# A change to a kernel

A Trainium2 kernel in Tile for eight cores. Each change is traced through the code before it is run; then its result is given, and at the end why.

## The inputs

From the reference program:

~~~python
D_MODEL = 1024
BATCH = 1
SEQ = 4096
DEPTH = 1
D_MIX = D_MODEL
D_POOL = D_MIX // 2
D_CONV = D_MIX - D_POOL
POOL_WINDOWS = (2, 4, 8, 16)
N_POOL_GROUPS = len(POOL_WINDOWS)
POOL_GROUP_W = D_POOL // N_POOL_GROUPS
CONV_WIDTH = 31
N_CONV_GROUPS = 8
LN_EPS = 1e-5
DEEPNORM_ALPHA = (2.0 * DEPTH) ** 0.25
DEEPNORM_BETA = (8.0 * DEPTH) ** -0.25
IN_SPLITS = (D_POOL, D_POOL, 2 * D_CONV, D_CONV)
D_IN = sum(IN_SPLITS)
kernel_name = "hybrid_pool_conformer_conv_adaln_deepnorm"
_first_inputs = setup_float32
_narrow_inputs = setup_float32
~~~

The reference program's inputs, by name, type and shape, before any split over the cores:

~~~text
x: bfloat16 [1, 4096, 1024]
c: bfloat16 [1, 1024]
w_ada: bfloat16 [1024, 3072]
b_ada: bfloat16 [3072]
w_in: bfloat16 [1024, 2560]
b_in: bfloat16 [2560]
w_pool: bfloat16 [4, 128, 128]
b_pool: bfloat16 [4, 128]
ls_pool: bfloat16 [512]
w_dw: bfloat16 [31, 1, 512]
b_dw: bfloat16 [512]
ln_conv_g: bfloat16 [512]
ln_conv_b: bfloat16 [512]
w_pw: bfloat16 [512, 512]
b_pw: bfloat16 [512]
w_out: bfloat16 [1024, 1024]
b_out: bfloat16 [1024]
ln_post_g: bfloat16 [1024]
ln_post_b: bfloat16 [1024]
~~~

## The kernel

This version passes the check below. Lines that stand in the diff are not repeated here, as marked.

~~~python
import numpy as np
import concourse.bass as bass
import concourse.tile as tile
from concourse import mybir
from concourse.libnrt import ArmIdentity, get_dma_mask_from_physical
F32 = mybir.dt.float32
BF16 = mybir.dt.bfloat16
ACTF = mybir.ActivationFunctionType
OP = mybir.AluOpType
ET = mybir.EngineType
D = 1024
T = 512
HALO = 32
# ... lines 14 to 20 stand in the diff
        "b_ada": (("core_a", "core_b", "hbm"),),
    }
def kernel(tc, ins, outs):
    nc = tc.nc
    out = outs[0]
    x = ins["x"][0]
    with (
# ... lines 28 to 45 stand in the diff
    for t in range(4):
        xx = cp.tile([128, D], BF16, name=f"x{t}")
# ... lines 48 to 55 stand in the diff
        for g in range(4):
            w = 2 << g
            for t in range(16):
                tab[r, 1 + g * 16 + t] = (1.0 / min(t + 1, w)) if r == 0 else 1.0 / w
# ... lines 60 to 176 stand in the diff
        nc.vector.tensor_scalar(out=gcol[:], in0=idf[:], scalar1=mflat[:, 16 + b : 17 + b], scalar2=1.0 / ALPHA, op0=OP.mult, op1=OP.mult)
# ... lines 178 to 379 stand in the diff
~~~

## The check

Each version is built for the chip and then run in the instruction-level simulator with its race detector on. The run must end, and the outputs must be finite and agree with the reference within bounds. A version can fail by a data race, a semaphore race, a deadlock, NaN or inf, wrong values, a read of memory that it has not written, or a refusal by the build. The simulator fills memory that was never written with NaN and refuses most reads of bytes that still belong to an earlier tile. Tile gives a tile its slot at its first write; tiles of one tag take their slots in the order in which the code first writes them, while other ready work may be reordered; a deadlock over slots is found when the kernel is built. The race detector takes semaphore waits and drains, with what follows from them, as order. Queue order serves between TensorE's matmuls and transposes, except in the row-tile case below; on another engine it does not order a compute instruction's write after an earlier compute instruction's read, whatever the distance. It also counts as data races, when nothing orders them, two engines on one PSUM bank and 32-partition quadrant, reads included; two matmuls from different row tiles of one tiling mode into one bank and quadrant; and two Pool instructions in which different Q7 cores both read or both write the same 16 partitions, the cores being counted from each operand's start partition. A wait on an engine's compute instruction covers its earlier compute instructions. Most reads of SBUF or PSUM bytes last written under another tensor's name are refused, padding included.

## Change 1, to the kernel above

~~~diff
--- before.py
+++ after.py
@@ -14,7 +14,6 @@
 EPS = 1e-5
 ALPHA = 2.0 ** 0.25
 GROUPS = [list(range(8))]
-CHUNKS = [(0, 256), (256, 256)]
 def input_shard_spec():
     return {
         "w_ada": (None, ("core_a", "core_b", "hbm")),
@@ -28,18 +27,20 @@
         tc.sbuf_pool(name="const", bufs=1) as cp,
         tc.sbuf_pool(name="work", bufs=2) as wp,
         tc.sbuf_pool(name="big", bufs=1) as bp,
-        tc.sbuf_pool(name="stack", bufs=4) as stp,
+        tc.sbuf_pool(name="stack", bufs=2) as stp,
         tc.sbuf_pool(name="small", bufs=4) as sp,
         tc.tile_pool(name="acc", bufs=4, space=bass.MemoryType.PSUM) as pp,
         tc.tile_pool(name="outp", bufs=2, space=bass.MemoryType.PSUM) as op_pool,
     ):
-        _body(tc, nc, ins, x, out, cp, wp, bp, stp, sp, pp, op_pool)
-def _body(tc, nc, ins, x, out, cp, wp, bp, stp, sp, pp, op_pool):
-    pid = nc.sync.partition_id()
-    gath = cp.tile([128, 4, 8, D], BF16, name="gath")
-    crow = cp.tile([16, 128], BF16, name="crow")
-    nc.scalar.dma_start(out=crow[0:8, :], in_=ins["c"][0].rearrange("(b q) -> b q", q=128))
-    nc.scalar.dma_start(out=crow[8:11, :], in_=ins["b_ada"][:].rearrange("(b q) -> b q", q=128))
+        pid = nc.sync.partition_id()
+        with tc.manual_schedule():
+            _body(tc, nc, ins, x, out, pid, cp, wp, bp, stp, sp, pp, op_pool)
+def _body(tc, nc, ins, x, out, pid, cp, wp, bp, stp, sp, pp, op_pool):
+    gath = cp.tile([128, 4, 7, D], BF16, name="gath")
+    crow = cp.tile([8, 128], BF16, name="crow")
+    nc.scalar.dma_start(out=crow[:], in_=ins["c"][0].rearrange("(b q) -> b q", q=128))
+    brow = cp.tile([3, 128], BF16, name="brow")
+    nc.scalar.dma_start(out=brow[:], in_=ins["b_ada"][:].rearrange("(b q) -> b q", q=128))
     wada = gath[:, 0, 1:4, :].rearrange("p a d -> p (a d)").rearrange("p (k n) -> p k n", k=8)
     nc.sync.dma_start(out=wada, in_=ins["w_ada"][:, :].rearrange("(k p) n -> p k n", p=128))
     xt = []
@@ -48,8 +49,32 @@
         xt.append(xx)
     xh = gath[0:HALO, 0, 6, :]
     nc.sync.dma_start(out=xh, in_=x.rearrange("(r t) d -> r t d", r=8)[bass.ds((pid + 7) % 8, 1), T - HALO : T, :].rearrange("o t d -> (o t) d"))
-    for t in range(4):
+    for t in range(2):
         nc.sync.dma_start(out=xt[t][:], in_=x[bass.ds(pid * T + t * 128, 128), :])
+    idb = cp.tile([128, 128], BF16, name="idb")
+    nc.gpsimd.memset(idb[:], 0.0)
+    nc.gpsimd.affine_select(out=idb[:], in_=idb[:], compare_op=OP.not_equal, fill=1.0, base=0, pattern=[[-1, 128]], channel_multiplier=1)
+    wdwr = gath[0:31, 1, 3, 0:512]
+    nc.gpsimd.dma_start(out=wdwr, in_=ins["w_dw"][:, 0, :])
+    vrow = cp.tile([64, 128], BF16, name="vrow")
+    offs = {}
+    o = 0
+    for nm, n in (("b_in", 20), ("b_dw", 4), ("b_pool", 4), ("ln_conv_g", 4), ("ln_conv_b", 4), ("b_pw", 4), ("ls_pool", 4)):
+        src = ins[nm]
+        src = src[:, :] if nm == "b_pool" else src[:].rearrange("(b q) -> b q", q=128)
+        nc.gpsimd.dma_start(out=vrow[o : o + n, :], in_=src)
+        offs[nm] = o
+        o += n
+    NV = o
+    rev = cp.tile([31, 32], BF16, name="rev")
+    nc.gpsimd.memset(rev[:], 0.0)
+    nc.gpsimd.affine_select(out=rev[:], in_=rev[:], compare_op=OP.not_equal, fill=0.5, base=-30, pattern=[[1, 32]], channel_multiplier=1)
+    win = cp.tile([128, 8, 2560], BF16, name="win")
+    wind = ins["w_in"][:, :].rearrange("(k p) n -> p k n", p=128)
+    def load_win(c0, cn):
+        nc.sync.dma_start(out=win[:, :, c0 : c0 + cn], in_=wind[:, :, c0 : c0 + cn])
+    load_win(1536, 256)
+    load_win(1024, 256)
     tab = np.zeros((8, 1 + 4 * 16), np.float32)
     for r in range(8):
         tab[r, 0] = 0.0 if r == 0 else 1.0
@@ -60,117 +85,345 @@
     tabd = nc.inline_tensor(tab, name="core_tab")
     ctab = cp.tile([128, 65], F32, name="ctab")
     nc.sync.dma_start(out=ctab[:], in_=tabd[bass.ds(pid, 1), :].rearrange("o n -> (o n)").partition_broadcast(128))
-    vrow = cp.tile([64, 128], BF16, name="vrow")
-    offs = {}
-    o = 0
-    for nm, n in (("b_in", 20), ("b_pool", 4), ("b_dw", 4), ("ln_conv_g", 4), ("ln_conv_b", 4), ("b_pw", 4), ("ls_pool", 4)):
-        src = ins[nm]
-        src = src[:, :] if nm == "b_pool" else src[:].rearrange("(b q) -> b q", q=128)
-        nc.scalar.dma_start(out=vrow[o : o + n, :], in_=src)
-        offs[nm] = o
-        o += n
-    NV = o
-    wdwr = gath[0:31, 1, 3, 0:512]
-    nc.scalar.dma_start(out=wdwr, in_=ins["w_dw"][:, 0, :])
-    win = cp.tile([128, 8, 2560], BF16, name="win")
-    wind = ins["w_in"][:, :].rearrange("(k p) n -> p k n", p=128)
-    for c0, cn in ((1024, 256), (1536, 256), (1280, 256), (1792, 256), (0, 512), (512, 512), (2048, 512)):
-        nc.sync.dma_start(out=win[:, :, c0 : c0 + cn], in_=wind[:, :, c0 : c0 + cn])
+    load_win(1792, 256)
+    load_win(1280, 256)
+    for t in range(2, 4):
+        nc.sync.dma_start(out=xt[t][:], in_=x[bass.ds(pid * T + t * 128, 128), :])
+    load_win(0, 512)
+    load_win(512, 512)
+    load_win(2048, 512)
     wpool = cp.tile([128, 4, 128], BF16, name="wpool")
     nc.sync.dma_start(out=wpool[:], in_=ins["w_pool"][:, :, :].rearrange("g c d -> c g d"))
     wpw = cp.tile([128, 4, 512], BF16, name="wpw")
     nc.sync.dma_start(out=wpw[:], in_=ins["w_pw"][:, :].rearrange("(k p) n -> p k n", p=128))
-    wout = cp.tile([128, 8, D], BF16, name="wout")
-    nc.sync.dma_start(out=wout[:], in_=ins["w_out"][:, :].rearrange("(k p) n -> p k n", p=128))
-    bcast = {}
-    for nm in ("ln_post_g", "ln_post_b"):
-        b = cp.tile([128, D], BF16, name=f"bc_{nm}")
-        nc.sync.dma_start(out=b[:], in_=ins[nm][:].partition_broadcast(128))
-        bcast[nm] = b
     bout = cp.tile([1, D], BF16, name="bout")
     nc.sync.dma_start(out=bout[:], in_=ins["b_out"][:].unsqueeze(0))
-    idf = cp.tile([128, 128], F32, name="idf")
-    nc.gpsimd.memset(idf[:], 0.0)
-    nc.gpsimd.affine_select(out=idf[:], in_=idf[:], compare_op=OP.not_equal, fill=1.0, base=0, pattern=[[-1, 128]], channel_multiplier=1)
-    idb = cp.tile([128, 128], BF16, name="idb")
-    nc.vector.tensor_copy(out=idb[:], in_=idf[:])
+    wout = cp.tile([128, 8, D], BF16, name="wout")
+    bcast = {}
+    nhalf = cp.tile([128, 8], F32, name="nhalf")
+    nc.vector.memset(nhalf[:], -0.5)
+    warm = cp.tile([128, 1], F32, name="warm")
+    nc.scalar.activation(out=warm[:], in_=nhalf[:, 0:1], func=ACTF.Silu)
     onesf = cp.tile([128, 128], F32, name="onesf")
     nc.vector.memset(onesf[:], 1.0)
     onecol = cp.tile([128, 1], BF16, name="onecol")
     nc.vector.memset(onecol[:], 1.0 / 512.0)
     onerow = cp.tile([1, 128], BF16, name="onerow")
     nc.vector.memset(onerow[:], 1.0)
-    nhalf = cp.tile([128, 8], F32, name="nhalf")
-    nc.vector.memset(nhalf[:], -0.5)
-    rev = cp.tile([31, 32], BF16, name="rev")
-    nc.gpsimd.memset(rev[:], 0.0)
-    nc.gpsimd.affine_select(out=rev[:], in_=rev[:], compare_op=OP.not_equal, fill=0.5, base=-30, pattern=[[1, 32]], channel_multiplier=1)
+    mv = cp.tile([128, 5, 2], F32, name="mv")
+    nc.vector.memset(mv[:], 1.0)
+    idf = cp.tile([128, 128], F32, name="idf")
+    nc.vector.tensor_copy(out=idf[:], in_=idb[:])
     i32 = cp.tile([128, 32], BF16, name="i32")
     nc.vector.tensor_add(i32[:], idb[:, 0:32], idb[:, 32:64])
     nc.vector.tensor_add(i32[:], i32[:], idb[:, 64:96])
     nc.vector.tensor_add(i32[:], i32[:], idb[:, 96:128])
-    ctp = pp.tile([128, 16], BF16, name="ctp", tag="acc")
-    nc.tensor.transpose(ctp[:, 0:11], crow[0:11, :], idb[0:11, 0:11])
+    ctp = op_pool.tile([128, 16], BF16, name="ctp", tag="outp")
+    nc.tensor.transpose(ctp[:, 0:8], crow[:], idb[0:8, 0:8])
     csil = cp.tile([128, 8], BF16, name="csil")
     nc.scalar.activation(out=csil[:], in_=ctp[:, 0:8], func=ACTF.Silu)
-    bada = cp.tile([128, 3], F32, name="bada")
-    nc.vector.tensor_copy(out=bada[:], in_=ctp[:, 8:11])
-    mps = pp.tile([128, 3], F32, name="mps", tag="acc")
-    for j in range(3):
-        for k in range(8):
-            nc.tensor.matmul(mps[:, j : j + 1], lhsT=wada[:, k, 128 * j : 128 * j + 128], rhs=csil[:, k : k + 1], start=(k == 0), stop=(k == 7))
+    mps = op_pool.tile([128, 3], F32, name="mps", tag="outp")
+    nc.tensor.matmul(mps[:], lhsT=brow[:], rhs=idb[0:3, 0:3], start=True, stop=False)
+    for k in range(8):
+        for j in range(3):
+            nc.tensor.matmul(mps[:, j : j + 1], lhsT=wada[:, k, 128 * j : 128 * j + 128], rhs=csil[:, k : k + 1], start=False, stop=(k == 7))
     mloc = cp.tile([128, 3], F32, name="mloc")
-    nc.vector.tensor_add(mloc[:], mps[:], bada[:])
+    nc.scalar.copy(out=mloc[:], in_=mps[:])
+    wdrep = gath[0:31, 0, 4:6, :].rearrange("p a d -> p (a d)").rearrange("p (g j c) -> p g j c", g=16, j=4)
+    for j in range(4):
+        nc.vector.tensor_copy(out=wdrep[:, :, j, :], in_=wdwr.rearrange("i (g c) -> i g c", c=32))
     mall = cp.tile([128, 8, 3], F32, name="mall")
+    stats = cp.tile([128, 5, 2, 6], F32, name="stats")
+    rs = cp.tile([128, 5], F32, name="rs")
+    ve = cp.tile([128, 5], F32, name="ve")
+    xnh = gath[0:HALO, 0, 5, :]
+    xn = [gath[:, 0, 0, :], gath[:, 1, 0, :], gath[:, 2, 0, :], gath[:, 3, 0, :]]
+    def ln_stats(i):
+        src, n = (xh, HALO) if i == 0 else (xt[i - 1][:], 128)
+        for h in range(2):
+            nc.vector.bn_stats(out=stats[0:n, i, h, :], in_=src[:, 512 * h : 512 * h + 512])
+        nc.vector.bn_aggr(out=mv[0:n, i, :], in_=stats[0:n, i, :, :].rearrange("p a b -> p (a b)"))
+    def ln_rstd(i0, i1):
+        nc.vector.tensor_scalar(out=ve[:, i0:i1], in0=mv[:, i0:i1, 1], scalar1=EPS, scalar2=None, op0=OP.add)
+        nc.gpsimd.tensor_tensor(out=rs[:, i0:i1], in0=ve[:, i0:i1], in1=nhalf[:, 0 : i1 - i0], op=OP.pow)
+    def ln_norm(i):
+        src, y, n = (xh, xnh, HALO) if i == 0 else (xt[i - 1][:], xn[i - 1], 128)
+        nc.vector.tensor_scalar(out=y, in0=src, scalar1=mv[0:n, i, 0:1], scalar2=rs[0:n, i : i + 1], op0=OP.subtract, op1=OP.mult)
     with tc.collective(replica_groups=GROUPS, shared_outs=[mall[:]], sems=1) as cc:
         (recv,) = cc.sems
         inc = cc.remote_dma_broadcast_einops(mall[:], mloc[:], remote_sem=recv, repeat="R p f -> S p R f")
         cc.wait_inc(recv, inc, acquire=[mall[:]])
+    s2 = cp.tile([128, 2], F32, name="s2")
+    dump = gath[:, 2, 1, :]
+    nc.scalar.activation(out=dump, in_=xt[1][:], func=ACTF.Identity, accum_out=s2[:, 0:1])
+    dump2 = gath[:, 2, 2, :]
+    nc.scalar.activation(out=dump2, in_=xt[1][:], func=ACTF.Square, accum_out=s2[:, 1:2])
+    ln_stats(0)
+    ln_stats(1)
+    nc.vector.tensor_scalar(out=mv[:, 2, 0:1], in0=s2[:, 0:1], scalar1=1.0 / D, scalar2=None, op0=OP.mult)
+    msq = cp.tile([128, 1], F32, name="msq")
+    nc.vector.tensor_mul(msq[:], mv[:, 2, 0:1], mv[:, 2, 0:1])
+    nc.vector.scalar_tensor_tensor(out=msq[:], in0=s2[:, 1:2], scalar=1.0 / D, in1=msq[:], op0=OP.mult, op1=OP.subtract)
+    nc.vector.tensor_scalar(out=mv[:, 2, 1:2], in0=msq[:], scalar1=0.0, scalar2=None, op0=OP.max)
+    ln_rstd(0, 3)
+    for i in range(3):
+        ln_norm(i)
+    vps = op_pool.tile([128, 64], BF16, name="vps", tag="outp")
+    nc.tensor.transpose(vps[:, 0:NV], vrow[0:NV, :], idb[0:NV, 0:NV])
+    vcol = cp.tile([128, 64], F32, name="vcol")
+    nc.scalar.copy(out=vcol[:, 0:NV], in_=vps[:, 0:NV])
+    def vec(nm, b):
+        return vcol[:, offs[nm] + b : offs[nm] + b + 1]
+    hbias = cp.tile([128, 4], F32, name="hbias")
+    nc.scalar.mul(hbias[:], vcol[:, 12:16], 0.5)
+    wdps = op_pool.tile([128, 16, 32], F32, name="wdps", tag="outp")
+    for bg in range(16):
+        nc.tensor.matmul(wdps[:, bg, :], lhsT=wdrep[:, bg, :, :].rearrange("i j c -> i (j c)"), rhs=rev[:], start=True, stop=True)
     mflat = mall[:].rearrange("p r f -> p (r f)")
     shift = mflat[:, 0:8]
     scale1 = cp.tile([128, 8], F32, name="scale1")
     nc.vector.tensor_scalar(out=scale1[:], in0=mflat[:, 8:16], scalar1=1.0, scalar2=None, op0=OP.add)
-    vps = pp.tile([128, 64], BF16, name="vps", tag="acc")
-    nc.tensor.transpose(vps[:, 0:NV], vrow[0:NV, :], idb[0:NV, 0:NV])
-    vcol = cp.tile([128, 64], F32, name="vcol")
-    nc.vector.tensor_copy(out=vcol[:, 0:NV], in_=vps[:, 0:NV])
-    def vec(nm, b):
-        return vcol[:, offs[nm] + b : offs[nm] + b + 1]
-    hbias = cp.tile([128, 4], F32, name="hbias")
-    nc.vector.tensor_scalar(out=hbias[:], in0=vcol[:, 12:16], scalar1=0.5, scalar2=None, op0=OP.mult)
-    stats = cp.tile([128, 5, 2, 6], F32, name="stats")
-    mv = cp.tile([128, 5, 2], F32, name="mv")
-    rs = cp.tile([128, 5], F32, name="rs")
-    xn = []
-    for i in (4, 0, 1, 2, 3):
-        src, n = (xh, HALO) if i == 4 else (xt[i][:], 128)
+    hT = cp.tile([128, 8, HALO + T], BF16, name="hT")
+    u = cp.tile([128, 4, HALO + T], BF16, name="u")
+    v = cp.tile([128, 4, HALO + T], BF16, name="v")
+    m0 = ctab[:, 0:1]
+    CH = [(0, HALO + 256), (HALO + 256, HALO + 512)]
+    CL = 256
+    S = CL + 28
+    def transposes(ci):
+        lo, hi = CH[ci]
+        n = hi - lo
+        for k2 in range(4):
+            tp = pp.tile([128, 2, n], BF16, name="tp", tag="acc")
+            for kk in range(2):
+                f = slice(128 * (2 * k2 + kk), 128 * (2 * k2 + kk) + 128)
+                q = 0
+                if ci == 0:
+                    nc.tensor.transpose(tp[:, kk, 0:HALO], xnh[:, f], idb[0:HALO, 0:HALO])
+                    q = HALO
+                for t in range(2):
+                    nc.tensor.transpose(tp[:, kk, q + 128 * t : q + 128 * t + 128], xn[2 * ci + t][:, f], idb[:])
+            for kk in range(2):
+                k = 2 * k2 + kk
+                if kk:
+                    nc.scalar.activation(out=hT[:, k, lo:hi], in_=tp[:, kk, :], func=ACTF.Identity, scale=scale1[:, k : k + 1], bias=shift[:, k : k + 1])
+                else:
+                    nc.vector.tensor_scalar(out=hT[:, k, lo:hi], in0=tp[:, kk, :], scalar1=scale1[:, k : k + 1], scalar2=shift[:, k : k + 1], op0=OP.mult, op1=OP.add)
+    def project(blk, lo, hi):
+        ps = pp.tile([128, hi - lo], F32, name="pj", tag="acc")
+        for k in range(8):
+            nc.tensor.matmul(ps[:], lhsT=win[:, k, 128 * blk : 128 * blk + 128], rhs=hT[:, k, lo:hi], start=(k == 0), stop=(k == 7))
+        return ps
+    def glu(ci, b):
+        lo, hi = CH[ci]
+        n = hi - lo
+        pg = project(12 + b, lo, hi)
+        th = wp.tile([128, n], F32, name="th")
+        nc.scalar.activation(out=th[:], in_=pg[:], func=ACTF.Tanh, scale=0.5, bias=hbias[:, b : b + 1])
+        pa = project(8 + b, lo, hi)
+        av = wp.tile([128, n], F32, name="av")
+        nc.scalar.activation(out=av[:], in_=pa[:], func=ACTF.Identity, bias=vec("b_in", 8 + b))
+        nc.vector.scalar_tensor_tensor(out=v[:, b, lo:hi], in0=th[:], scalar=1.0, in1=av[:], op0=OP.add, op1=OP.mult)
+        if ci == 0:
+            nc.vector.tensor_scalar(out=v[:, b, 0:HALO], in0=v[:, b, 0:HALO], scalar1=m0, scalar2=None, op0=OP.mult)
+    sts = {}
+    def stack(ci):
+        a0 = HALO + CL * ci
+        st = stp.tile([128, 4, 4, S], BF16, name="st")
+        sts[ci] = st
+        for j in range(4):
+            lo = a0 - 28 - j
+            for g in range(4):
+                nc.sync.dma_start(out=st[32 * j : 32 * j + 32, :, g, :], in_=v[32 * g : 32 * g + 32, :, lo : lo + S])
+    def proj_u(ci):
+        lo, hi = CH[ci]
+        for b in range(4):
+            pu = project(b, lo, hi)
+            nc.vector.tensor_scalar(out=u[:, b, lo:hi], in0=pu[:], scalar1=vec("b_in", b), scalar2=None, op0=OP.add)
+        if ci == 0:
+            nc.vector.tensor_scalar(out=u[:, :, 0:HALO], in0=u[:, :, 0:HALO], scalar1=m0, scalar2=None, op0=OP.mult)
+    pooled = bp.tile([128, 4, CL], BF16, name="pooled")
+    sza = bp.tile([128, 4, CL], BF16, name="sza")
+    szb = bp.tile([128, 4, CL], BF16, name="szb")
+    yT = bp.tile([128, 8, CL], BF16, name="yT")
+    def windows(ci):
+        a0 = HALO + CL * ci
+        e0 = a0 + CL
+        cl = CL
+        wb = bp.tile([128, 4, 16 + cl], BF16, name="wb")
+        L = a0 - 16
+        nc.gpsimd.tensor_tensor(out=wb[:], in0=u[:, :, L:e0], in1=u[:, :, L - 1 : e0 - 1], op=OP.add)
+        wbn = bp.tile([128, 4, 16 + cl], BF16, name="wbn")
+        nc.gpsimd.tensor_tensor(out=wbn[:, 1:4, 2:], in0=wb[:, 1:4, 2:], in1=wb[:, 1:4, : 14 + cl], op=OP.add)
+        nc.gpsimd.tensor_tensor(out=wb[:, 2:4, 6:], in0=wbn[:, 2:4, 6:], in1=wbn[:, 2:4, 2 : 12 + cl], op=OP.add)
+        nc.gpsimd.tensor_tensor(out=wbn[:, 3:4, 14:], in0=wb[:, 3:4, 14:], in1=wb[:, 3:4, 6 : 8 + cl], op=OP.add)
+        return wb, wbn
+    def pool_sub(ci, w2):
+        wb, wbn = w2
+        a0 = HALO + CL * ci
+        e0 = a0 + CL
+        for g in range(4):
+            s = (wb, wbn, wb, wbn)[g]
+            lo = 0
+            if ci == 0:
+                tmp = sp.tile([128, 16], F32, name="ptmp")
+                nc.vector.tensor_mul(tmp[:], s[:, g, 16:32], ctab[:, 1 + 16 * g : 17 + 16 * g])
+                nc.vector.tensor_sub(pooled[:, g, 0:16], tmp[:], u[:, g, a0 : a0 + 16])
+                lo = 16
+            nc.vector.scalar_tensor_tensor(out=pooled[:, g, lo:], in0=s[:, g, 16 + lo :], scalar=1.0 / (2 << g), in1=u[:, g, a0 + lo : e0], op0=OP.mult, op1=OP.subtract)
+    def proj_z(ci, blk0, dst):
+        a0 = HALO + CL * ci
+        for b in range(4):
+            pz = project(blk0 + b, a0, a0 + CL)
+            nc.scalar.activation(out=dst[:, b, :], in_=pz[:], func=ACTF.Silu, bias=vec("b_in", blk0 + b))
+    def pool_mm():
+        for g in range(4):
+            ps = pp.tile([128, CL], F32, name="pm", tag="acc")
+            nc.tensor.matmul(ps[:], lhsT=wpool[:, g, :], rhs=pooled[:, g, :], start=True, stop=True)
+            nc.vector.scalar_tensor_tensor(out=yT[:, g, :], in0=ps[:], scalar=vec("b_pool", g), in1=sza[:, g, :], op0=OP.add, op1=OP.mult)
+    yc = bp.tile([128, 4, CL], BF16, name="yc")
+    ysq = bp.tile([128, 4, CL], BF16, name="ysq")
+    wc = cp.tile([128, 128, 32], BF16, name="wc")
+    def conv(ci, q, n):
+        for b in range(4):
+            ps = pp.tile([128, n], F32, name="pc", tag="acc")
+            for k in range(8):
+                for g in range(4):
+                    nc.tensor.matmul(ps[32 * g : 32 * g + 32, :], lhsT=wc[:, (4 * b + g) * 8 + k, :], rhs=sts[ci][:, b, g, 28 - 4 * k + q : 28 - 4 * k + q + n], start=(k == 0), stop=(k == 7), tile_position=(0, 32 * g))
+            nc.scalar.activation(out=yc[:, b, q : q + n], in_=ps[:], func=ACTF.Identity, bias=vec("b_dw", b))
+            nc.vector.tensor_mul(ysq[:, b, q : q + n], yc[:, b, q : q + n], yc[:, b, q : q + n])
+    def conv_stats(q, n):
+        nt = n // 128
+        sps = pp.tile([128, nt, 2], F32, name="sps", tag="acc")
+        for t in range(nt):
+            for s, src in enumerate((yc, ysq)):
+                for b in range(4):
+                    nc.tensor.matmul(sps[:, t, s : s + 1], lhsT=src[:, b, q + 128 * t : q + 128 * t + 128], rhs=onecol[:], start=(b == 0), stop=(b == 3))
+        mu = sp.tile([128, nt, 2], F32, name="mu")
+        nc.vector.tensor_copy(out=mu[:], in_=sps[:])
+        vr = sp.tile([128, nt], F32, name="vr")
+        nc.vector.tensor_mul(vr[:], mu[:, :, 0], mu[:, :, 0])
+        nc.vector.scalar_tensor_tensor(out=vr[:], in0=mu[:, :, 1], scalar=EPS, in1=vr[:], op0=OP.add, op1=OP.subtract)
+        nc.vector.tensor_scalar(out=vr[:], in0=vr[:], scalar1=EPS, scalar2=None, op0=OP.max)
+        rsd = sp.tile([128, nt], F32, name="rsd")
+        nc.gpsimd.tensor_tensor(out=rsd[:], in0=vr[:], in1=nhalf[:, 0:nt], op=OP.pow)
+        mrs = sp.tile([128, nt], F32, name="mrs")
+        nc.vector.tensor_mul(mrs[:], mu[:, :, 0], rsd[:])
+        dgs = []
+        for t in range(nt):
+            for s in (rsd, mrs):
+                dg = sp.tile([128, 128], F32, name="dg")
+                nc.vector.tensor_scalar(out=dg[:], in0=idf[:], scalar1=s[:, t : t + 1], scalar2=None, op0=OP.mult)
+                dgs.append(dg)
+        return dgs
+    def conv_ln(dgs, q, n):
+        rb = pp.tile([128, n], F32, name="rb", tag="acc")
+        mb = pp.tile([128, n], F32, name="mb", tag="acc")
+        for t in range(n // 128):
+            f = slice(128 * t, 128 * t + 128)
+            nc.tensor.matmul(rb[:, f], lhsT=onesf[:], rhs=dgs[2 * t][:], start=True, stop=True)
+            nc.tensor.matmul(mb[:, f], lhsT=onesf[:], rhs=dgs[2 * t + 1][:], start=True, stop=True)
+        for b in range(4):
+            t1 = wp.tile([128, n], F32, name="t1", tag="th")
+            nc.vector.tensor_mul(t1[:], yc[:, b, q : q + n], rb[:])
+            t2 = wp.tile([128, n], F32, name="t2", tag="av")
+            nc.vector.tensor_sub(t2[:], t1[:], mb[:])
+            nc.scalar.activation(out=ysq[:, b, q : q + n], in_=t2[:], func=ACTF.Silu, scale=vec("ln_conv_g", b), bias=vec("ln_conv_b", b))
+    def pointwise(q, n):
+        for b in range(4):
+            ps = pp.tile([128, n], F32, name="pw", tag="acc")
+            for k in range(4):
+                nc.tensor.matmul(ps[:], lhsT=wpw[:, k, 128 * b : 128 * b + 128], rhs=ysq[:, k, q : q + n], start=(k == 0), stop=(k == 3))
+            nc.vector.scalar_tensor_tensor(out=yT[:, 4 + b, q : q + n], in0=ps[:], scalar=vec("b_pw", b), in1=szb[:, b, q : q + n], op0=OP.add, op1=OP.mult)
+    zps = {}
+    def out_first(ti):
+        zp = op_pool.tile([128, D], F32, name="zp", tag="outp")
+        zps[ti] = zp
+        q = 128 * (ti % 2)
         for h in range(2):
-            nc.vector.bn_stats(out=stats[0:n, i, h, :], in_=src[:, 512 * h : 512 * h + 512])
-        nc.vector.bn_aggr(out=mv[0:n, i, :], in_=stats[0:n, i, :, :].rearrange("p a b -> p (a b)"))
-        ve = sp.tile([128, 1], F32, name="ve")
-        nc.vector.tensor_scalar(out=ve[0:n], in0=mv[0:n, i, 1:2], scalar1=EPS, scalar2=None, op0=OP.add)
-        nc.gpsimd.tensor_tensor(out=rs[0:n, i : i + 1], in0=ve[0:n], in1=nhalf[0:n, 0:1], op=OP.pow)
-        y = gath[0:HALO, 0, 7, :] if i == 4 else gath[:, i, 0, :]
-        nc.vector.tensor_scalar(out=y, in0=src, scalar1=mv[0:n, i, 0:1], scalar2=rs[0:n, i : i + 1], op0=OP.subtract, op1=OP.mult)
-        xn.append(y)
-    xnh, xn = xn[0], xn[1:]
-    wdps = pp.tile([128, 16, 32], F32, name="wdps", tag="acc")
-    wdrep = gath[0:31, 0, 4:6, :].rearrange("p a d -> p (a d)").rearrange("p (g j c) -> p g j c", g=16, j=4)
-    for j in range(4):
-        nc.gpsimd.tensor_copy(out=wdrep[:, :, j, :], in_=wdwr.rearrange("i (g c) -> i g c", c=32))
-    for bg in range(16):
-        nc.tensor.matmul(wdps[:, bg, :], lhsT=wdrep[:, bg, :, :].rearrange("i j c -> i (j c)"), rhs=rev[:], start=True, stop=True)
+            f = slice(512 * h, 512 * h + 512)
+            nc.tensor.matmul(zp[:, f], lhsT=idb[:], rhs=xt[ti][:, f], start=True, stop=False)
+            nc.tensor.matmul(zp[:, f], lhsT=onerow[:], rhs=bout[:, f], start=False, stop=False)
+            for k in range(4):
+                nc.tensor.matmul(zp[:, f], lhsT=yT[:, k, q : q + 128], rhs=wout[:, k, f], start=False, stop=False)
+    def out_rest(ti):
+        zp = zps[ti]
+        q = 128 * (ti % 2)
+        zst = sp.tile([128, 2, 6], F32, name="zst")
+        for h in range(2):
+            f = slice(512 * h, 512 * h + 512)
+            for k in range(4, 8):
+                nc.tensor.matmul(zp[:, f], lhsT=yT[:, k, q : q + 128], rhs=wout[:, k, f], start=False, stop=(k == 7))
+            nc.vector.bn_stats(out=zst[:, h, :], in_=zp[:, f])
+        zmv = sp.tile([128, 2], F32, name="zmv")
+        nc.vector.bn_aggr(out=zmv[:], in_=zst[:].rearrange("p a b -> p (a b)"))
+        zve = sp.tile([128, 1], F32, name="zve")
+        nc.vector.tensor_scalar(out=zve[:], in0=zmv[:, 1:2], scalar1=EPS / (ALPHA * ALPHA), scalar2=None, op0=OP.add)
+        zrs = sp.tile([128, 1], F32, name="zrs")
+        nc.gpsimd.tensor_tensor(out=zrs[:], in0=zve[:], in1=nhalf[:, 0:1], op=OP.pow)
+        znm = sp.tile([128, 1], F32, name="znm")
+        nc.vector.scalar_tensor_tensor(out=znm[:], in0=zmv[:, 0:1], scalar=-1.0, in1=zrs[:], op0=OP.mult, op1=OP.mult)
+        o1 = wp.tile([128, D], BF16, name="o1")
+        nc.scalar.activation(out=o1[:], in_=zp[:], func=ACTF.Identity, scale=zrs[:], bias=znm[:])
+        nc.vector.tensor_mul(o1[:], o1[:], bcast["ln_post_g"][:])
+        nc.vector.tensor_add(o1[:], o1[:], bcast["ln_post_b"][:])
+        return o1
+    phys = {}
+    for k in range(128):
+        a = ArmIdentity(k, n=128)
+        phys[a.logical] = a.pa
+    total = 0
+    for r in range(1, 8):
+        total += bin(get_dma_mask_from_physical(phys[r].phys, phys[0].phys)).count("1")
+    ov = out[0].rearrange("(r t p) d -> p r t d", r=8, p=128)
+    def deliver(cc, ti, o3):
+        sem = cc.sems[ti]
+        for arm in tc.SwitchCoreId([ET.Pool, ET.SP], n=128):
+            rank = arm.logical % 8
+            root = phys[arm.logical - rank]
+            if rank:
+                cc.remote_dma(
+                    gath[:, ti, rank - 1, :],
+                    o3[:],
+                    remote_sem=sem,
+                    pid=root.pnc,
+                    routing_id=root.rid,
+                    dma_engine_mask=get_dma_mask_from_physical(arm.pa.phys, root.phys),
+                )
+            else:
+                nc.sync.dma_start(out=ov[:, 0, ti, :], in_=o3[:])
+                cc.wait_entry_barrier(synchronizes=[gath[:]])
+                cc.wait_inc(sem, total, acquire=[gath[:]])
+                nc.sync.dma_start(out=ov[:, 1:8, ti, :], in_=gath[:, ti, :, :])
+    transposes(0)
     wq = cp.tile([128, 16, 8], BF16, name="wq")
     for j in range(4):
         s = slice(32 * j, 32 * j + 32)
         nc.vector.tensor_copy(out=wq[s], in_=wdps[s].rearrange("p g (k j) -> p g k j", j=4)[:, :, :, j])
-    wc = cp.tile([128, 128, 32], BF16, name="wc")
     nc.gpsimd.tensor_tensor(
         out=wc[:],
         in0=wq[:].rearrange("p g k -> p (g k)").unsqueeze(2).to_broadcast([128, 128, 32]),
         in1=i32[:].unsqueeze(1).to_broadcast([128, 128, 32]),
         op=OP.mult,
     )
+    for b in range(4):
+        glu(0, b)
+        if b == 1:
+            ln_stats(3)
+        if b == 2:
+            ln_stats(4)
+            ln_rstd(3, 5)
+    stack(0)
+    nc.sync.dma_start(out=wout[:, 0:4, :], in_=ins["w_out"][0:512, :].rearrange("(k p) n -> p k n", p=128))
+    nc.sync.dma_start(out=wout[:, 4:8, :], in_=ins["w_out"][512:1024, :].rearrange("(k p) n -> p k n", p=128))
+    for nm in ("ln_post_g", "ln_post_b"):
+        bt = cp.tile([128, D], BF16, name=f"bc_{nm}")
+        nc.sync.dma_start(out=bt[:], in_=ins[nm][:].partition_broadcast(128))
+        bcast[nm] = bt
+    proj_u(0)
+    w2 = windows(0)
+    ln_norm(3)
+    ln_norm(4)
     gps = op_pool.tile([128, D], F32, name="gps", tag="outp")
     for b in range(8):
         gcol = sp.tile([128, 128], F32, name="gcol", tag="dg")
@@ -178,202 +431,49 @@
         nc.tensor.matmul(gps[:, 128 * b : 128 * b + 128], lhsT=onesf[:], rhs=gcol[:], start=True, stop=True)
     gate = gath[:, 1, 1:3, :].rearrange("p a d -> p (a d)").bitcast(F32)
     nc.scalar.copy(out=gate, in_=gps[:])
-    gb = bout
-    nc.vector.tensor_mul(gb[:], gate[0:1, :], bout[:])
-    for k in range(8):
+    proj_z(0, 4, sza)
+    pool_sub(0, w2)
+    proj_z(0, 16, szb)
+    pool_mm()
+    transposes(1)
+    nc.vector.tensor_mul(bout[:], gate[0:1, :], bout[:])
+    for k in range(4, 8):
         nc.gpsimd.tensor_tensor(out=wout[:, k, :], in0=wout[:, k, :], in1=gate, op=OP.mult)
-        if k < 4:
-            nc.gpsimd.tensor_scalar(out=wout[:, k, :], in0=wout[:, k, :], scalar1=vec("ls_pool", k), scalar2=None, op0=OP.mult)
-    hT = cp.tile([128, 8, HALO + T], BF16, name="hT")
-    u = cp.tile([128, 4, HALO + T], BF16, name="u")
-    v = cp.tile([128, 4, HALO + T], BF16, name="v")
-    m0 = ctab[:, 0:1]
-    phys = {}
-    for k in range(128):
-        a = ArmIdentity(k, n=128)
-        phys[a.logical] = a.pa
-    total = 0
-    for r in range(1, 8):
-        total += bin(get_dma_mask_from_physical(phys[r].phys, phys[0].phys)).count("1")
-    for ci, (c0, cl) in enumerate(CHUNKS):
-        _transpose(nc, ci, c0, cl, locals())
-    cc2 = tc.collective(replica_groups=GROUPS, shared_outs=[gath[:]], sems=4)
-    with cc2 as cc:
-        for ci, (c0, cl) in enumerate(CHUNKS):
-            _chunk(tc, nc, cc, ci, c0, cl, locals())
-def _span(ci, c0, cl):
-    a0 = HALO + c0
-    return a0, (0 if ci == 0 else a0), a0 + cl
-def _transpose(nc, ci, c0, cl, E):
-    pp, hT, idb = E["pp"], E["hT"], E["idb"]
-    a0, h0, e0 = _span(ci, c0, cl)
-    n1 = e0 - h0
-    ntile = cl // 128
-    for k in range(8):
-        tp = pp.tile([128, n1], BF16, name="tp", tag="acc")
-        f = slice(128 * k, 128 * k + 128)
-        if ci == 0:
-            nc.tensor.transpose(tp[:, 0:HALO], E["xnh"][:, f], idb[0:HALO, 0:HALO])
-        for t in range(ntile):
-            q = a0 - h0 + 128 * t
-            nc.tensor.transpose(tp[:, q : q + 128], E["xn"][c0 // 128 + t][:, f], idb[:])
-        if k % 2:
-            nc.scalar.activation(out=hT[:, k, h0:e0], in_=tp[:], func=ACTF.Identity, scale=E["scale1"][:, k : k + 1], bias=E["shift"][:, k : k + 1])
-        else:
-            nc.vector.tensor_scalar(out=hT[:, k, h0:e0], in0=tp[:], scalar1=E["scale1"][:, k : k + 1], scalar2=E["shift"][:, k : k + 1], op0=OP.mult, op1=OP.add)
-def _chunk(tc, nc, cc, ci, c0, cl, E):
-    wp, bp, stp, sp, pp, op_pool = E["wp"], E["bp"], E["stp"], E["sp"], E["pp"], E["op_pool"]
-    hT, u, v, vec, win = E["hT"], E["u"], E["v"], E["vec"], E["win"]
-    idb, idf = E["idb"], E["idf"]
-    a0, h0, e0 = _span(ci, c0, cl)
-    n1 = e0 - h0
-    ntile = cl // 128
-    def project(blk, lo, name):
-        ps = pp.tile([128, e0 - lo], F32, name=name, tag="acc")
-        for k in range(8):
-            nc.tensor.matmul(ps[:], lhsT=win[:, k, 128 * blk : 128 * blk + 128], rhs=hT[:, k, lo:e0], start=(k == 0), stop=(k == 7))
-        return ps
-    S = cl + 28
-    sts = []
-    for b in range(4):
-        pg = project(12 + b, h0, "pg")
-        th = wp.tile([128, n1], F32, name="th")
-        nc.scalar.activation(out=th[:], in_=pg[:], func=ACTF.Tanh, scale=0.5, bias=E["hbias"][:, b : b + 1])
-        pa = project(8 + b, h0, "pa")
-        av = wp.tile([128, n1], F32, name="av")
-        nc.scalar.activation(out=av[:], in_=pa[:], func=ACTF.Identity, bias=vec("b_in", 8 + b))
-        nc.vector.scalar_tensor_tensor(out=v[:, b, h0:e0], in0=th[:], scalar=1.0, in1=av[:], op0=OP.add, op1=OP.mult)
-        if ci == 0:
-            nc.vector.tensor_scalar(out=v[:, b, 0:HALO], in0=v[:, b, 0:HALO], scalar1=E["m0"], scalar2=None, op0=OP.mult)
-        st = stp.tile([128, 4, S], BF16, name="st")
-        sts.append(st)
-        for j in range(4):
-            lo = a0 - 28 - j
-            for g in range(4):
-                nc.sync.dma_start(out=st[32 * j : 32 * j + 32, g, :], in_=v[32 * g : 32 * g + 32, b, lo : lo + S])
-    for b in range(4):
-        pu = project(b, h0, "pu")
-        nc.vector.tensor_scalar(out=u[:, b, h0:e0], in0=pu[:], scalar1=vec("b_in", b), scalar2=None, op0=OP.add)
-    if ci == 0:
-        nc.vector.tensor_scalar(out=u[:, :, 0:HALO], in0=u[:, :, 0:HALO], scalar1=E["m0"], scalar2=None, op0=OP.mult)
-    wb = bp.tile([128, 4, 16 + cl], BF16, name="wb")
-    L = a0 - 16
-    nc.gpsimd.tensor_tensor(out=wb[:], in0=u[:, :, L:e0], in1=u[:, :, L - 1 : e0 - 1], op=OP.add)
-    wbn = bp.tile([128, 4, 16 + cl], BF16, name="wbn")
-    nc.gpsimd.tensor_tensor(out=wbn[:, 1:4, 2:], in0=wb[:, 1:4, 2:], in1=wb[:, 1:4, : 14 + cl], op=OP.add)
-    nc.gpsimd.tensor_tensor(out=wb[:, 2:4, 6:], in0=wbn[:, 2:4, 6:], in1=wbn[:, 2:4, 2 : 12 + cl], op=OP.add)
-    nc.gpsimd.tensor_tensor(out=wbn[:, 3:4, 14:], in0=wb[:, 3:4, 14:], in1=wb[:, 3:4, 6 : 8 + cl], op=OP.add)
-    pooled = bp.tile([128, 4, cl], BF16, name="pooled")
-    for g in range(4):
-        s = (wb, wbn, wb, wbn)[g]
-        lo = 0
-        if ci == 0:
-            tmp = sp.tile([128, 16], F32, name="ptmp")
-            nc.vector.tensor_mul(tmp[:], s[:, g, 16:32], E["ctab"][:, 1 + 16 * g : 17 + 16 * g])
-            nc.vector.tensor_sub(pooled[:, g, 0:16], tmp[:], u[:, g, a0 : a0 + 16])
-            lo = 16
-        nc.vector.scalar_tensor_tensor(out=pooled[:, g, lo:], in0=s[:, g, 16 + lo :], scalar=1.0 / (2 << g), in1=u[:, g, a0 + lo : e0], op0=OP.mult, op1=OP.subtract)
-    sza = bp.tile([128, 4, cl], BF16, name="sza")
-    for b in range(4):
-        pz = project(4 + b, a0, "pz")
-        nc.scalar.activation(out=sza[:, b, :], in_=pz[:], func=ACTF.Silu, bias=vec("b_in", 4 + b))
-    szb = bp.tile([128, 4, cl], BF16, name="szb")
-    for b in range(4):
-        pz = project(16 + b, a0, "pz")
-        nc.scalar.activation(out=szb[:, b, :], in_=pz[:], func=ACTF.Silu, bias=vec("b_in", 16 + b))
-    yT = bp.tile([128, 8, cl], BF16, name="yT")
-    for g in range(4):
-        ps = pp.tile([128, cl], F32, name="pp_", tag="acc")
-        nc.tensor.matmul(ps[:], lhsT=E["wpool"][:, g, :], rhs=pooled[:, g, :], start=True, stop=True)
-        nc.vector.scalar_tensor_tensor(out=yT[:, g, :], in0=ps[:], scalar=vec("b_pool", g), in1=sza[:, g, :], op0=OP.add, op1=OP.mult)
-    yc = bp.tile([128, 4, cl], BF16, name="yc")
-    ysq = bp.tile([128, 4, cl], BF16, name="ysq")
-    wc = E["wc"]
-    for b in range(4):
-        ps = pp.tile([128, cl], F32, name="pc", tag="acc")
-        for k in range(8):
-            for g in range(4):
-                nc.tensor.matmul(ps[32 * g : 32 * g + 32, :], lhsT=wc[:, (4 * b + g) * 8 + k, :], rhs=sts[b][:, g, 28 - 4 * k : 28 - 4 * k + cl], start=(k == 0), stop=(k == 7), tile_position=(0, 32 * g))
-        nc.scalar.activation(out=yc[:, b, :], in_=ps[:], func=ACTF.Identity, bias=vec("b_dw", b))
-        nc.vector.tensor_mul(ysq[:, b, :], yc[:, b, :], yc[:, b, :])
-    sps = pp.tile([128, ntile, 2], F32, name="sps", tag="acc")
-    for t in range(ntile):
-        for s, src in enumerate((yc, ysq)):
-            for b in range(4):
-                nc.tensor.matmul(sps[:, t, s : s + 1], lhsT=src[:, b, 128 * t : 128 * t + 128], rhs=E["onecol"][:], start=(b == 0), stop=(b == 3))
-    mu = sp.tile([128, ntile, 2], F32, name="mu")
-    nc.vector.tensor_copy(out=mu[:], in_=sps[:])
-    vr = sp.tile([128, ntile], F32, name="vr")
-    nc.vector.tensor_mul(vr[:], mu[:, :, 0], mu[:, :, 0])
-    nc.vector.scalar_tensor_tensor(out=vr[:], in0=mu[:, :, 1], scalar=EPS, in1=vr[:], op0=OP.add, op1=OP.subtract)
-    nc.vector.tensor_scalar(out=vr[:], in0=vr[:], scalar1=EPS, scalar2=None, op0=OP.max)
-    rsd = sp.tile([128, ntile], F32, name="rsd")
-    nc.gpsimd.tensor_tensor(out=rsd[:], in0=vr[:], in1=E["nhalf"][:, 0:ntile], op=OP.pow)
-    mrs = sp.tile([128, ntile], F32, name="mrs")
-    nc.vector.tensor_mul(mrs[:], mu[:, :, 0], rsd[:])
-    rb = pp.tile([128, cl], F32, name="rb", tag="acc")
-    mb = pp.tile([128, cl], F32, name="mb", tag="acc")
-    for t in range(ntile):
-        f = slice(128 * t, 128 * t + 128)
-        for s, dst in ((rsd, rb), (mrs, mb)):
-            dg = sp.tile([128, 128], F32, name="dg")
-            nc.vector.tensor_scalar(out=dg[:], in0=idf[:], scalar1=s[:, t : t + 1], scalar2=None, op0=OP.mult)
-            nc.tensor.matmul(dst[:, f], lhsT=E["onesf"][:], rhs=dg[:], start=True, stop=True)
-    sv = ysq
-    for b in range(4):
-        t1 = wp.tile([128, cl], F32, name="t1", tag="th")
-        nc.vector.tensor_mul(t1[:], yc[:, b, :], rb[:])
-        t2 = wp.tile([128, cl], F32, name="t2", tag="av")
-        nc.vector.tensor_sub(t2[:], t1[:], mb[:])
-        nc.scalar.activation(out=sv[:, b, :], in_=t2[:], func=ACTF.Silu, scale=vec("ln_conv_g", b), bias=vec("ln_conv_b", b))
-    for b in range(4):
-        ps = pp.tile([128, cl], F32, name="pw", tag="acc")
-        for k in range(4):
-            nc.tensor.matmul(ps[:], lhsT=E["wpw"][:, k, 128 * b : 128 * b + 128], rhs=sv[:, k, :], start=(k == 0), stop=(k == 3))
-        nc.vector.scalar_tensor_tensor(out=yT[:, 4 + b, :], in0=ps[:], scalar=vec("b_pw", b), in1=szb[:, b, :], op0=OP.add, op1=OP.mult)
-    for t in range(ntile):
-        ti = c0 // 128 + t
-        zp = op_pool.tile([128, D], F32, name="zp", tag="outp")
-        zst = sp.tile([128, 2, 6], F32, name="zst")
-        for h in range(2):
-            f = slice(512 * h, 512 * h + 512)
-            nc.tensor.matmul(zp[:, f], lhsT=idb[:], rhs=E["xt"][ti][:, f], start=True, stop=False)
-            nc.tensor.matmul(zp[:, f], lhsT=E["onerow"][:], rhs=E["gb"][:, f], start=False, stop=False)
-            for k in range(8):
-                nc.tensor.matmul(zp[:, f], lhsT=yT[:, k, 128 * t : 128 * t + 128], rhs=E["wout"][:, k, f], start=False, stop=(k == 7))
-            nc.vector.bn_stats(out=zst[:, h, :], in_=zp[:, f])
-        zmv = sp.tile([128, 2], F32, name="zmv")
-        nc.vector.bn_aggr(out=zmv[:], in_=zst[:].rearrange("p a b -> p (a b)"))
-        zve = sp.tile([128, 1], F32, name="zve")
-        nc.vector.tensor_scalar(out=zve[:], in0=zmv[:, 1:2], scalar1=EPS / (ALPHA * ALPHA), scalar2=None, op0=OP.add)
-        zrs = sp.tile([128, 1], F32, name="zrs")
-        nc.gpsimd.tensor_tensor(out=zrs[:], in0=zve[:], in1=E["nhalf"][:, 0:1], op=OP.pow)
-        znm = sp.tile([128, 1], F32, name="znm")
-        nc.vector.scalar_tensor_tensor(out=znm[:], in0=zmv[:, 0:1], scalar=-1.0, in1=zrs[:], op0=OP.mult, op1=OP.mult)
-        o1 = wp.tile([128, D], BF16, name="o1")
-        nc.scalar.activation(out=o1[:], in_=zp[:], func=ACTF.Identity, scale=zrs[:], bias=znm[:])
-        nc.vector.tensor_mul(o1[:], o1[:], E["bcast"]["ln_post_g"][:])
-        o3 = o1
-        nc.vector.tensor_add(o3[:], o1[:], E["bcast"]["ln_post_b"][:])
-        _deliver(tc, nc, cc, ti, o3, E)
-def _deliver(tc, nc, cc, ti, o3, E):
-    gath, out, phys = E["gath"], E["out"], E["phys"]
-    ov = out[0].rearrange("(r t p) d -> p r t d", r=8, p=128)
-    sem = cc.sems[ti]
-    for arm in tc.SwitchCoreId([ET.Pool, ET.SP], n=128):
-        rank = arm.logical % 8
-        root = phys[arm.logical - rank]
-        if rank:
-            cc.remote_dma(
-                gath[:, ti, rank, :],
-                o3[:],
-                remote_sem=sem,
-                pid=root.pnc,
-                routing_id=root.rid,
-                dma_engine_mask=get_dma_mask_from_physical(arm.pa.phys, root.phys),
-            )
-        else:
-            nc.sync.dma_start(out=ov[:, 0, ti, :], in_=o3[:])
-            cc.wait_entry_barrier(synchronizes=[gath[:]])
-            cc.wait_inc(sem, E["total"], acquire=[gath[:]])
-            nc.sync.dma_start(out=ov[:, 1:8, ti, :], in_=gath[:, ti, 1:8, :])
+    conv(0, 0, 256)
+    dgs = conv_stats(0, 256)
+    glu(1, 0)
+    glu(1, 1)
+    conv_ln(dgs, 0, 256)
+    for k in range(4):
+        nc.vector.scalar_tensor_tensor(out=wout[:, k, :], in0=wout[:, k, :], scalar=vec("ls_pool", k), in1=gate, op0=OP.mult, op1=OP.mult)
+    glu(1, 2)
+    pointwise(0, 256)
+    glu(1, 3)
+    stack(1)
+    with tc.collective(replica_groups=GROUPS, shared_outs=[gath[:]], sems=4) as cc:
+        out_first(0)
+        o3 = out_rest(0)
+        deliver(cc, 0, o3)
+        proj_u(1)
+        w2 = windows(1)
+        out_first(1)
+        o3 = out_rest(1)
+        deliver(cc, 1, o3)
+        proj_z(1, 4, sza)
+        pool_sub(1, w2)
+        proj_z(1, 16, szb)
+        pool_mm()
+        conv(1, 0, 128)
+        dga = conv_stats(0, 128)
+        conv(1, 128, 128)
+        dgb = conv_stats(128, 128)
+        out_first(2)
+        conv_ln(dga, 0, 128)
+        pointwise(0, 128)
+        o3 = out_rest(2)
+        deliver(cc, 2, o3)
+        out_first(3)
+        conv_ln(dgb, 128, 128)
+        pointwise(128, 128)
+        o3 = out_rest(3)
+        deliver(cc, 3, o3)
~~~

### Trace

1. Hunks in the diff's order.
 - `CHUNKS` goes, and `stack` drops from 4 buffers to 2.
 - `pid` is taken early and the body runs under `tc.manual_schedule()`.
 - `gath` shrinks to `[128, 4, 7, D]`. `crow` becomes 8 rows and `brow` is new.
 - Loads are reordered. `idb` is built on Pool and `idf` is copied from it. `vrow` and `wdwr` load from the Pool queue.
 - `ctp`, `mps`, `vps` and `wdps` move to PSUM tag `outp`. The bias of `mps` enters by matmul.
 - `wdrep` copies move to VectorE and earlier. `xnh` moves to `gath[0:HALO, 0, 5, :]`.
 - Layer-norm statistics are split, and tile 1 uses ScalarE sums through `dump` and `dump2`.
 - `_chunk` becomes small functions; `st` holds four blocks `[128, 4, 4, S]`.
 - `deliver` indexes `rank - 1`. The tail interleaves the two chunks, the second in two halves.

2. SBUF space. Is there still room? Per partition, in bytes, padded to 32. In `const`: `gath` 57344, `win` 40960, `wout` 16384, `hT` 8704, `u` and `v` 8704, `xt` 8192, `wc` 8192, `wpw` 4096, the two broadcasts 4096, `bout` 2048, `wpool` 1024, and small tiles 4000, together 163744. `big`: 6144 + 4096 + 4096 + 4352 = 18688. `stack`: 2 × 4·4·284·2 = 18176. `work`: 4608 + 4096 = 8704. `small`: about 3584. The sum is 212896. The Trainium skill's SBUF page gives roughly 208 KiB usable, which is 212992. It fits by 96 bytes, narrowly; the unknown is allocator overhead.

3. PSUM space. Tag `acc`: the largest tiles are `pj` at 288·4 = 1152 bytes and `tp` at 2·288·2 = 1152, one bank each, four in all. Tag `outp`: `zp` and `gps` are 4096 bytes, two banks each, two slots. 4 + 4 = 8 banks, exactly full.

4. Can the `outp` slots deadlock in code order? The sequence is `ctp`, `mps`, `vps`, `wdps`, `gps`, then `zp` 0 to 3. `vps` needs `ctp` free (last read: `csil`). `wdps` needs `mps` free (last read: `mloc`). `gps` needs `vps` free (`vcol`). `zp` 0 needs `wdps` free (the `wq` copies), and `zp` 1 needs `gps` free (the `gate` copy). `zp` 2 and 3 follow the `o1` activations of 0 and 1. Each release is issued before the new first write.

5. Tag `dg`, four slots. Eight `gcol` tiles are used one after another. Chunk 0 takes four `dg`, freed in `conv_ln(dgs, 0, 256)`. Chunk 1 takes two in `dga` and two in `dgb`, four live at most. In `work`, `o1` of tile 2 waits for the delivery of tile 0, and that needs nothing from tile 2. No cycle shows.

6. The `mps` accumulation. `nc.tensor.matmul(mps[:], lhsT=brow[:], rhs=idb[0:3, 0:3], start=True, stop=False)` is the only start in the bank, over columns 0 to 2. The 24 later matmuls have `start=False`, so by the skill's PSUM page they add where the bits are set. First trip k=0, j=0 adds onto the bias; the last, k=7, j=2, does too. Sound.

7. Uninitialised halo rows. `ln_rstd(0, 3)` reads `mv[:, 0:3, 1]` on 128 partitions, while `ln_stats(0)` writes only 32. `nc.vector.memset(mv[:], 1.0)` fills the rest first.

8. Scratch use of `gath`, the riskiest part after the shrink. Block `[.,0,.]` holds: row 0 `xn[0]`; rows 1 to 3 `wada`; rows 4 and 5, partitions 0 to 30, `wdrep`; row 6 `xh`; and now row 5, partitions 0 to 31, `xnh`, previously at row 7. Do `wdrep` and `xnh` overlap? `wdrep` is `gath[0:31, 0, 4:6, :]` viewed as `(g j c)` with g=16, j=4, c=32, so group bg starts at element 128·bg. bg 0 to 7 fill row 4, elements 0 to 1023. bg 8 begins at element 1024, which is row 5, and bg 15 ends at 2047. `xnh = gath[0:HALO, 0, 5, :]` covers that whole second half. The bytes are shared.

9. Are the lifetimes disjoint? Writers in code order: the four `nc.vector.tensor_copy(out=wdrep[:, :, j, :], ...)` come first. Then, after the `mall` collective, `for i in range(3): ln_norm(i)` runs with i=0 writing `y = xnh`. Only afterwards come the 16 reads `nc.tensor.matmul(wdps[:, bg, :], lhsT=wdrep[:, bg, :, :]...)`. Dependency tracking puts each read after the last earlier writer in code order, so it enforces this order. For bg=0 and bg=7 the read gets filter weights from row 4. For bg=8 through bg=15 it gets 128 normalised halo values per partition.

10. Does anything rewrite row 5 in between? Between `ln_norm(2)` and the `wdps` loop stand `vps`, `vcol` and `hbias`; none touches `gath`. `dump` and `dump2` are in block 2, and `wdwr` is in block 1, row 3. Nothing restores the weights. The name is the same tile and every byte was written, so no refused read or NaN follows. The accesses are ordered, so no race arises.

11. Where does it go? `wdps[:, 8:16, :]` feeds `wq[:, 8:16, :]`, and that feeds `wc` indices 64 to 127. `conv` uses `wc[:, (4 * b + g) * 8 + k, :]`; for b=2, g=0, k=0 that is 64. So channel blocks b=2 and b=3 convolve with normalised activations of order one, halved by `rev`, instead of the filter taps. Layer norm mixes all four blocks through `sps`, then `pointwise` and `out_rest` carry it into every output row. `xnh` itself, read later by `transposes(0)`, is correct.

12. Remaining places. `deliver` sends to `rank - 1` for ranks 1 to 7, rows 0 to 6, and the root stores all seven into `ov[:, 1:8, ti, :]`. The indices match. Scratch `xn[2]`, `xn[3]` and `gate` are last used before the second collective opens. The conv slice for q=128, k=0 reads 156 to 283, inside S=284.

13. Weighing. The overwritten `wdrep` half is certain on every schedule and on every core. The only doubt at an earlier stage is the 96-byte SBUF margin, which on the printed sizes fits. The forecast is finite outputs that miss the reference.

Verdict before the run: it gives wrong values (chance of passing: 4 in 100).

### Result

The version was refused by the build.

~~~text
ValueError: Not enough space for pool "small" with 3.5 kb per partition, max_allocated=0 in MemoryType.SB. There was 3.4375 kb per partition left
Pool allocated at kernel.py:37
~~~

## Trying a fix

Pool "small" needs 3.5 kb, its 11 tags times 4 buffers: 896 × 4 = 3584 bytes. The message leaves 3.4375 kb, 3520 bytes, so 64 are missing. The other pools recount to 163744 + 18688 + 18176 + 8704 = 209312, which implies 212832 bytes in all, 160 below step 2's limit. The change shrank `gath` by 8192 but doubled the stack pool by 9088 with `st` of four blocks, and added `brow`, `s2` and others. A repair must free at least 64 bytes. `vrow` takes 256 and is dead after the `vps` transpose, so unused `gath[., 3, 1, .]` can hold it while `st` stays. The build stop also hid the fault of steps 8 to 10: `xnh` overwrites half of `wdrep`. It moves to unused block 1, row 4.

~~~diff
--- before.py
+++ after.py
@@ -57,5 +57,5 @@
     wdwr = gath[0:31, 1, 3, 0:512]
     nc.gpsimd.dma_start(out=wdwr, in_=ins["w_dw"][:, 0, :])
-    vrow = cp.tile([64, 128], BF16, name="vrow")
+    vrow = gath[0:64, 3, 1, 0:128]
     offs = {}
     o = 0
@@ -137,5 +137,5 @@
     rs = cp.tile([128, 5], F32, name="rs")
     ve = cp.tile([128, 5], F32, name="ve")
-    xnh = gath[0:HALO, 0, 5, :]
+    xnh = gath[0:HALO, 1, 4, :]
     xn = [gath[:, 0, 0, :], gath[:, 1, 0, :], gath[:, 2, 0, :], gath[:, 3, 0, :]]
     def ln_stats(i):
~~~

Freeing 256 bytes leaves 3776 for the 3584 of "small", a margin of 192. Both new places are untouched by `xn`, `gate`, `wdwr`, `dump` and `dump2`, and are last read before the second collective opens. All filter groups then reach `wdps` intact. The remaining risk is a later allocation larger than 192 bytes, or another fault in the reordered code that the refused build hid; a pass is likelier than not. Chance of passing: 80 in 100.

The patched version stopped with an error in the simulator.

~~~text
concourse.bass_interp.WorkerFailure: Worker process crashed during simulation: 1 (exit code 1), 2 (exit code 1), 3 (exit code 1), 4 (exit code 1), 5 (exit code 1), 6 (exit code 1), 7 (exit code 1), 8 (exit code 1)
Worker 1 raised RuntimeError: I-215: start=False matmul into mps_191 outside an open accumulation group in that PSUM bank (none started, already stopped, or the data belongs to another group): missing start=True?
(The other workers' errors are in this exception's `raised`, and on stderr.)
~~~

### A second try, on top of the first

The build now passes, so the space fault is gone; it had hidden this one, a rule of the simulator on accumulation groups. One matmul with `start=True, stop=False` opens a group over `mps[:]`, then `k` is the outer loop, so `stop=(k == 7)` comes at j=0, j=1 and j=2 in turn. After the stop at k=7, j=0, two `start=False` matmuls remain for the same bank and quadrants: "already stopped" likely names these. The message names the matmul only as I-215, and does not say whether a one-column write counts as part of the wider group. The change set it off by merging three closed groups under one bias start. A repair must give each column its own start and stop, finished before the next. The `zp` halves lie in separate banks with one stop each; `conv` keeps its earlier form per quadrant.

~~~diff
--- before.py
+++ after.py
@@ -124,7 +124,7 @@
     nc.scalar.activation(out=csil[:], in_=ctp[:, 0:8], func=ACTF.Silu)
     mps = op_pool.tile([128, 3], F32, name="mps", tag="outp")
-    nc.tensor.matmul(mps[:], lhsT=brow[:], rhs=idb[0:3, 0:3], start=True, stop=False)
-    for k in range(8):
-        for j in range(3):
+    for j in range(3):
+        nc.tensor.matmul(mps[:, j : j + 1], lhsT=brow[:], rhs=idb[0:3, j : j + 1], start=True, stop=False)
+        for k in range(8):
             nc.tensor.matmul(mps[:, j : j + 1], lhsT=wada[:, k, 128 * j : 128 * j + 128], rhs=csil[:, k : k + 1], start=False, stop=(k == 7))
     mloc = cp.tile([128, 3], F32, name="mloc")
~~~

Each column now runs bias first, eight additions, then its only stop, over one and the same output range. Column `j` of `idb[0:3, :]` picks row `j` of `brow`, so the bias is right. A later start clears bits but leaves finished columns' data. The matmul count rises from 25 to 27 and no space is added. What remains is a further fault in the reordered code behind this early stop, which keeps the odds short of certain. Chance of passing: 80 in 100.

The patched version passed the check.

The run confirms that the three hunks together pass; it was not made on a chip, and no run tested the `xnh` hunk alone. The patch cures the shortage and the overwrite, and keeps the change except the places of `vrow` and `xnh` and the split and order of the `mps` matmuls. "A repair must give each column its own start and stop" is too strong: one stop at k=7, j=2 was not tried. By the skill's PSUM page the old `mps` order adds correctly; that hunk only quiets the check.

## Why change 1 failed

A pool is refused when its padded bytes per partition exceed what is left; this rule, from the first message, decides the case. Before the change four stack slots of 2272 bytes left room beside the larger `gath`.

Two further rules applied once the version could be built. A read gets the last write before it in code order, so scratch in `gath` must not be reused before its last read. The original `xnh` in row 7 lay clear of `wdrep`.

The second rule is the simulator's: a plain `start=False` matmul, written as here, needs an accumulation group still open in its bank. The original finished all eight `k` of one column before the next column's start, and added the bias on VectorE. The Trainium skill's PSUM page gives the stop flag no effect on the data or the bits, so this last fault is one of the check and not of the sums.

On a chip. The build refuses this version, so no program exists and nothing reaches a chip.

The trace in hindsight. Step 2 closed with "It fits by 96 bytes, narrowly; the unknown is allocator overhead." It took the Trainium skill's SBUF figure, given there only as about 208 KiB, as an exact limit. The message implies a limit 160 bytes lower; what holds those bytes is not printed. Step 13 then ranked the margin below a value fault that only a built program could show.

Step 6 called the `mps` accumulation "Sound". That holds for the written-bits, but the simulator also follows when a group is stopped, and its stop came at k=7, j=0 with two matmuls to go. Once the space was cured, the simulator stopped the run at a matmul into `mps`; its message names it only as I-215, and these two are the likely place.

Steps 8 to 11 name a real overlap of `xnh` and `wdrep`, and the code supports them. No run reached its wrong values: the build refused first, and the first try had already moved `xnh`. The verdict of failure was right, its kind was not.

To carry over. When a change trades one large SBUF buffer for others and the byte total lands within a few hundred bytes of an approximate limit, treat a build refusal as the first outcome to rank, ahead of any fault that needs a built program. When an accumulation is reordered, follow the stops as well as the starts in each PSUM bank.
